# A change to a kernel

A Trainium2 kernel in raw Bass. Each change is traced through the code before it is run; then its result is given, and at the end why.

## The inputs

From the reference program:

~~~python
D_MODEL = 1024
BATCH = 1
SEQ = 512
DEPTH = 2
DEC_BATCH = 1
DEC_SEQ = 32
PAST_LEN = 256
CHUNK = 64
Q_BLOCK = 128
H_A = 4
D_A = D_MODEL // 16
DV_A = 2 * D_A
ATT_WIDTH = H_A * DV_A
H_M = 4
D_M = D_MODEL // 16
ML_WIDTH = H_M * D_M
CONV_CH = D_MODEL // 4
CONV_K = 3
MIX_WIDTH = ATT_WIDTH + ML_WIDTH + CONV_CH
H_X = 4
D_X = D_MODEL // H_X
N_MEM = 256
D_FF = -(-8 * D_MODEL // (3 * 256)) * 256
NUM_BUCKETS = 32
MAX_DISTANCE = 128
EPS = 1e-6
IN_WIDTHS = (H_A * 2 * D_A, H_A * 2 * D_A, H_A * DV_A, ML_WIDTH, ML_WIDTH, ML_WIDTH, ML_WIDTH, H_M, H_M, CONV_CH, CONV_CH, CONV_CH)
IN_COLS = sum(IN_WIDTHS)
kernel_name = 'hybrid_streaming_encoder_step'
~~~

The reference program's inputs, by name, type and shape:

~~~text
x_prompt: float32 [1, 512, 1024]
x_sample: float32 [1, 32, 1024]
mem_prompt: float32 [1, 256, 1024]
cache_att_k: float32 [2, 1, 256, 4, 128]
cache_att_v: float32 [2, 1, 256, 4, 128]
cache_mem_k: float32 [2, 1, 256, 4, 256]
cache_mem_v: float32 [2, 1, 256, 4, 256]
state_mlstm_C: float32 [2, 1, 4, 64, 64]
state_mlstm_n: float32 [2, 1, 4, 64]
state_mlstm_m: float32 [2, 1, 4]
state_conv: float32 [2, 1, 2, 256]
norm_mix: float32 [2, 1024]
w_in: float32 [2, 1024, 3336]
mlstm_gate_bias: float32 [2, 2, 4]
conv_w: float32 [2, 3, 256]
lambda_params: float32 [2, 4, 64]
norm_att_heads: float32 [2, 512]
norm_mlstm_heads: float32 [2, 256]
w_out: float32 [2, 1024, 1024]
norm_cross: float32 [2, 1024]
w_cq: float32 [2, 1024, 1024]
w_ck: float32 [2, 1024, 1024]
w_cv: float32 [2, 1024, 1024]
w_co: float32 [2, 1024, 1024]
norm_ffn: float32 [2, 1024]
w_gate: float32 [2, 1024, 2816]
w_up: float32 [2, 1024, 2816]
w_down: float32 [2, 2816, 1024]
rel_bias: float32 [32, 4]
norm_final: float32 [1024]
~~~

## The kernel

This version passes the check below. Parts that the changes do not touch are left out, as marked.

~~~python
import math
from contextlib import ExitStack
import concourse.bass as bass
import numpy as np
from concourse import mybir
F32 = mybir.dt.float32
F32R = mybir.dt.float32r
I32 = mybir.dt.int32
ALU = mybir.AluOpType
ACT = mybir.ActivationFunctionType
AX = mybir.AxisListType
P = 128
D = 1024
KT = D // P
SEQ, DEC, PAST, N_MEM = 512, 32, 256, 256
DEPTH = 2
T = SEQ + DEC
HALF = T // 2
HALVES = ((0, HALF), (HALF, T))
H_A, D_A, DV_A = 4, 64, 128
H_M, D_M, L_M = 4, 64, 64
NC_M = SEQ // L_M + 1
TM = NC_M * L_M
HC = H_M * NC_M
H_X, D_X = 4, 256
D_FF = 2816
FT = D_FF // P
FFH = FT // 2
EPS = 1e-6
MASKED = -1e30
BIAS_SCALE = 8.0
NQ = SEQ // P
OFF = {}
# ... lines 34 to 36 left out
    OFF[_n] = _at
    _at += _w
ML_FILL = [("qa", 1), ("ka", 1)]
ATT_FILL = [("va", 1), ("ck", 0), ("cv", 0), ("qa", 2), ("ka", 2), ("va", 2), ("qa", 3), ("ka", 3), ("va", 3),
            ("ck", 1), ("cv", 1), ("ck", 2), ("cv", 2), ("ck", 3), ("cv", 3), ("ck", 4), ("ck", 5)]
CROSS_FILL = [[("cq", 2), ("cq", 3), ("cv", 4), ("cv", 5)], [("cq", 4), ("cq", 5), ("ck", 6), ("ck", 7)],
              [("cq", 6), ("cq", 7), ("cv", 6), ("cv", 7)], []]
FINISHED = (4, 5, 0, 1, 2, 3)
KORD = (0, 1, 4, 5, 6, 7, 2, 3)
C_ID, C_ANTI, C_BLK, C_MASK, C_SEL, C_CHUNK, C_HOT = 0, 128, 256, 384, 448, 704, 713
C_ALL = C_HOT + 640
RAW, LA = 3, 1
NHL = LA + 1
# ... lines 50 to 70 left out
def build_units():
    units, tiles, steps = [], [], []
    def tile(kind, j):
        if kind in ("ml", "gates", "o", "b", "c", "h", "qa", "ka", "va"):
            name, jj = (("mq", "mk", "mv")[j // 2], j % 2) if kind == "ml" else (kind, j)
            parts, m = [("w_in", 0, KT, OFF[name] + P * jj, 0)], 8 if kind == "gates" else P
        elif kind in ("down0", "down1"):
            f = int(kind[-1])
            parts, m = [("w_down", f * FFH, 6, P * j, 0), ("w_down", f * FFH + 6, FFH - 6, P * j, 6)], P
        else:
            parts, m = [("w_" + kind, 0, KT, P * j, 0)], P
        out = []
        for n, (w, r0, nk, c0, k0) in enumerate(parts):
            units.append(dict(w=w, r0=r0, nk=nk, c0=c0, m=m, k0=k0, tile=len(tiles), slot=len(tiles) % 2,
                              first=n == 0, last=n == len(parts) - 1, kind=kind, j=j))
            cut = [0, nk] if kind in ("ck", "cv", "down0", "down1") else [0, KT - 1, KT] if (kind, j) in (("out", 0), ("out", 1)) else \
                [0, 2, 5, KT] if (kind, j) in (("gates", 0), ("cq", 0), ("gate", 0)) else [0, nk // 2, nk]
            out += [("unit", (len(units) - 1, a, b)) for a, b in zip(cut, cut[1:])]
        tiles.append((kind, j, len(units) - 1))
        return out
    def weave(phases, fill):
        items = []
        for f in fill:
            items += [(f, 0)] if f[0] in ("ck", "cv") else [(f, 0), (f, 1)]
        made, done = {}, 0
        for n, (before, behind) in enumerate(phases):
            steps.extend(before)
            upto = round((n + 1) * len(items) / len(phases))
            for f, half in items[done:upto]:
                if half == 0:
                    made[f] = tile(*f)
                steps.append(made[f][half])
                if f[0] == "ck" and f[1] % 2:
                    steps.append(("mk_turn", f[1] // 2))
            done = upto
            steps.extend(behind)
    steps.append(("pads", 0))
    gates = tile("gates", 0)
    steps.extend([gates[0], ("norm_sum", 0), gates[1], ("norm", 0), gates[2]])
    between = {0: [("params", 0)], 1: [("rows_scan", 0)], 2: [("rows_last", 0)], 3: [("rows_carry", 0)],
               4: [("rows_turn", 0)], 5: [("lam", 0)]}
    for n in range(6):
        steps.extend(tile("ml", n))
        steps.extend(between[n])
    for n in range(2):
        steps.extend(tile("o", n))
    ml = []
    for b in range(3):
        ml += [([(step, b)], []) for step in ("ml_score", "ml_turn", "ml_state", "ml_floor", "ml_out")]
    ml[-1][1].append(("a_turn", 0))
    weave(ml, [("c", 0), ("h", 0), ("b", 0), ("c", 1), ("h", 1), ("b", 1), ("qa", 0), ("ka", 0), ("va", 0)] + ML_FILL)
    jobs = [(h, i) for h in range(H_A) for i in range(NQ + 1)]
    phases = []
    finish = {0: [("f_square", 4)], 1: [("f_sum", 4)], 2: [("f_scale", 4), ("f_square", 5)], 3: [("f_sum", 5)], 4: [("f_scale", 5)]}
    for n in range(len(jobs) + 3):
        ph, behind = [], []
# ... lines 127 to 144 left out
        phases[(NQ + 1) * (H_A - 1) + n][0].append(("f_split", k))
    weave(phases[:-1], ATT_FILL)
    steps.extend(phases[-1][0])
    o0, o1 = tile("out", 0), tile("out", 1)
    steps.extend([o0[0], ("f_sum", H_A - 1), ("f_scale", H_A - 1), o1[0], ("f_split", KORD[-1]), o0[1], o1[1], ("stat", ("out", 0))])
    def residual(kind, m0=0):
        for m in range(m0, KT):
            steps.extend(tile(kind, m))
            if m and kind != "down0":
                steps.append(("stat", (kind, m - 1)))
        if kind != "down0":
            steps.append(("stat", (kind, KT - 1)))
    residual("out", 2)
    q0 = tile("cq", 0)
    steps.extend([q0[0], ("norm_sum", 1), q0[1], ("norm", 1), q0[2]])
    jobs = [(h, i) for h in range(H_X) for i in range(NQ + 1)]
    phases = []
    for n in range(len(jobs) + 3):
        ph = []
        if 2 <= n < len(jobs) + 2:
            ph.append(("x_prob", jobs[n - 2]))
        if n >= 3 and jobs[n - 3][1] == NQ:
            ph += [("x_mix", (jobs[n - 3][0], 0)), ("x_mix", (jobs[n - 3][0], 1))]
        if 1 <= n <= len(jobs):
            ph.append(("x_soft", jobs[n - 1]))
        if n < len(jobs):
            if jobs[n][1] == 0:
                ph.append(("x_keys", jobs[n][0]))
            ph.append(("x_score", jobs[n]))
        phases.append((ph, []))
    steps.extend(tile("cq", 1))
    at = 0
    for h in range(H_X):
        n = (NQ + 1) if h < H_X - 1 else len(phases) - at
        weave(phases[at:at + n], CROSS_FILL[h])
        at += n
    residual("co")
    g0 = tile("gate", 0)
    steps.extend([g0[0], ("norm_sum", 2), g0[1], ("norm", 2), g0[2]])
    for f in range(2):
# ... lines 185 to 187 left out
            steps.extend(tile("up", f * FFH + m))
        residual(f"down{f}")
    return units, tiles, steps
def banks_of(kind, j):
    banks = {"params": (0,), "norm_sum": (2,), "norm": (2, 3), "rows_last": (1,), "rows_carry": (2,), "rows_turn": (0,),
             "ml_score": (0, 1, 2, 3), "ml_turn": (0, 1, 2, 3), "ml_state": (0, 1, 2, 3), "ml_floor": (0,),
             "ml_out": (0, 1, 2, 3), "a_turn": (0, 1, 2, 3), "a_score": (0, 1), "a_prob": (2,), "a_mix": (3,),
             "mk_turn": (3,), "f_sum": (2,), "f_scale": (2, 3), "x_keys": (3,), "x_prob": (2,), "x_mix": (2, 3)}
    if kind == "x_score":
        return (job(j) % 2,)
    return banks.get(kind, ())
def job(j):
    return (NQ + 1) * j[0] + j[1]
class Plan:
    def __init__(self):
        self.units, self.tiles, self.steps = build_units()
        self.tile_of = {(k, j): (n, u) for n, (k, j, u) in enumerate(self.tiles)}
        self.slot_freed, freed = [], [0, 0]
        for n, (kind, _, _) in enumerate(self.tiles):
# ... lines 207 to 210 left out
        for kind, j in self.steps:
# ... lines 212 to 215 left out
PLAN = Plan()
SUMS = [step for step in PLAN.steps if step[0] in ("norm_sum", "f_sum")]
INS = ["x_prompt", "x_sample", "mem_prompt", "cache_att_k", "cache_att_v", "cache_mem_k", "cache_mem_v",
# ... lines 219 to 221 left out
OUTS = [("y_prompt", (1, SEQ, D)), ("y_sample", (1, DEC, D)),
# ... lines 223 to 229 left out
EVEN_ODD = ((0, D_M), (D_M, P))
def ml_blocks(b):
    return [(b, c) for c in range(NC_M - 1)] if b < 2 else [(0, NC_M - 1), (1, NC_M - 1)]
def att_shape(i):
    return (P, P * i, P * (i + 1)) if i < NQ else (DEC, SEQ, PAST + DEC)
def hybrid_streaming_encoder_step(nc, dram, out):
    ctx = ExitStack()
    with ctx:
        ctx.enter_context(nc.allow_non_contiguous_dma(reason="a few short rows of parameters and states"))
        def sb(name, shape, dt=F32):
            return ctx.enter_context(nc.sbuf_tensor(name, shape, dt))
        def sem(name):
            return ctx.enter_context(nc.semaphore(name))
# ... lines 243 to 245 left out
        raw = sb("raw", [P, RAW, KT, P])
        w_hi = sb("w_hi", [P, NHL, KT, P], F32R)
        w_lo = sb("w_lo", [P, NHL, KT, P], F32R)
# ... lines 249 to 287 left out
        def region(name, shape, dt=F32, at=None):
            words = int(np.prod(shape[1:]))
            if at is None:
                at = top[0]
                top[0] += (words + 7) // 8 * 8
            assert at + words <= size, (name, at + words, size)
            return nc.alloc_sbuf_tensor_at(name, shape, dt, offset=base + 4 * at)
        FW = FFH * T
        mkT = region("mkT", [P, KT, N_MEM])
        mv = region("mv", [P, 2, D])
# ... lines 298 to 366 left out
        def bank(name):
            return ctx.enter_context(nc.psum_tensor(name, [P, 512], F32))
        proj = [[bank(f"proj{s}{h}") for h in range(2)] for s in range(2)]
        wk = [bank(f"work{b}") for b in range(4)]
        raw_in = [sem(f"raw_in{r}") for r in range(RAW)]
        split_hi, split_lo = sem("split_hi"), sem("split_lo")
        unit_done = sem("unit_done")
        slot_free = [sem(f"slot_free{s}") for s in range(2)]
# ... lines 375 to 394 left out
        k_stored, mk_stored, mv_stored = sem("k_stored"), sem("mk_stored"), sem("mv_stored")
# ... lines 396 to 398 left out
        sems = [*raw_in, split_hi, split_lo, unit_done, *slot_free, *full, *free, params_in, bias_in, rows_spread, root_ready, xn_hi_s, xn_lo_s, xg_hi_s, xg_lo_s, sq_ready, sq_added, head_sq, pads_set,
                o_sig, biased, ls_in, ls_out, scan_done, carry_done, gate_in, gate_exp, diag_done, conv_done, lam_sums,
                lam_exp, lam_done, ml_exp, ml_dec, ml_h, *past_in, a_neg, a_exp, a_ready, *xmem_in, x_negd, x_exp, x_ready,
                xo_hi_s, hid_in, g_act_s, hid_hi_s, hid_lo_s, k_stored, mk_stored, mv_stored, *v_stored, stored, own_dve,
                own_act]
        units, tiles, steps = PLAN.units, PLAN.tiles, PLAN.steps
        def mixers_stored(e):
            e.wait_ge(stored, 16 * 10)
            e.wait_ge(k_stored, 32 * H_A)
            for r in range(2):
                e.wait_ge(v_stored[r], 32 * (H_A // 2))
        def head_tile(k):
            return att_o[:, k, :] if k < H_A else mq[:, k - H_A, 0:T] if k < 6 else oc[:, k - 6, :]
        def next_operand(name):
            return {"out": (g_cross, xg_hi, xg_lo), "co": (g_ffn, xg_hi, xg_lo), "down1": (g_next, xn_hi, xn_lo)}[name]
        def stat_at(j):
            return KT * ("out", "co", "down1").index(j[0]) + j[1]
        def splits_next(n, a, b):
            return b == units[n]["nk"] if (units[n]["kind"], units[n]["j"]) == ("out", 1) else a == 0
        def memory_stored(e):
            e.wait_ge(mk_stored, 16 * H_X)
            e.wait_ge(mv_stored, 16)
        def token_sums(pe, bank, x, columns):
            n = columns.shape[-1]
            for t in range(NQ):
                nc.tensor.matmul(bank[:, n * t:n * t + n], x[:, P * t:P * t + P], columns, start=True, stop=True)
            return nc.tensor.matmul(bank[0:DEC, n * NQ:n * NQ + n], x[:, SEQ:T], columns, start=True, stop=True)
        def inverse_root(v, settle, n):
            x, w, r = ms[:, 0:n], ms_work[:, 0:n], root[:, 0:n]
            settle(v.tensor_scalar(w.bitcast(I32), x.bitcast(I32), 1, None, ALU.logical_shift_right))
            settle(v.tensor_scalar(r.bitcast(I32), w.bitcast(I32), -1, 0x5F3759DF, ALU.mult, ALU.add))
            for step in range(3):
                settle(v.tensor_tensor(w, x, r, ALU.mult))
                settle(v.scalar_tensor_tensor(out=w, in0=w, scalar=-0.5, in1=r, op0=ALU.mult, op1=ALU.mult))
                last = v.scalar_tensor_tensor(out=r, in0=w, scalar=1.5, in1=r, op0=ALU.add, op1=ALU.mult)
                if step < 2:
                    settle(last)
            return last
        def tile_full(e, kind, j):
            e.wait_ge(unit_done, PLAN.tile_of[kind, j][1] + 1)
        def tile_read(e, kind, j):
            n = PLAN.tile_of[kind, j][0]
            e.wait_ge(slot_free[n % 2], PLAN.slot_freed[n])
        def bank_full(e, kind, j, b):
            e.wait_ge(full[b], PLAN.fills[kind, j, b])
        def bank_read(e, kind, j, b):
            e.wait_ge(free[b], PLAN.fills[kind, j, b])
        def banks_free(e, kind, j):
            for b in banks_of(kind, j):
                if PLAN.filled_before[kind, j][b]:
                    e.wait_ge(free[b], PLAN.filled_before[kind, j][b])
# ... lines 450 to 452 left out
        with nc.Block() as block:
# ... lines 454 to 514 left out
            def _(dve):
# ... lines 516 to 542 left out
                for k in range(KT):
                    dve.wait_ge(p_mh, k + 1)
                    nc.vector.tensor_tensor(mem_lo[:, k, :], proj[k % 2][1][:, 0:N_MEM], mem_hi[:, k, :].bitcast(F32), ALU.subtract).then_inc(p_ml, 1)
                for h in range(H_A):
                    dve.wait_ge(p_bm, h + 1)
                    nc.vector.tensor_scalar(bias8[:, h, :], proj[h % 2][0][:], BIAS_SCALE, None, ALU.mult).then_inc(p_bc, 1)
                dve.wait_ge(p_bc, H_A)
                nc.vector.memset(bias8[0:64, :, SEQ - 64:SEQ], MASKED)
        nc.all_engine_barrier()
        with nc.Fori(0, DEPTH) as L:
            with nc.Block() as block:
                @block.sync
                def _(sp):
                    def load(dst, src, s):
                        sp.dma_start(dst, src).then_inc(s, 16)
                    def weights(n):
                        if n < len(units):
                            u, r = units[n], n % RAW
                            if n >= RAW:
                                sp.wait_ge(split_lo, n - RAW + 1)
                            w = of(u["w"]).rearrange("l (k p) n -> p (l k) n", p=P)
                            load(raw[:, r, 0:u["nk"], 0:u["m"]], w[:, u["r0"]:u["r0"] + u["nk"], u["c0"]:u["c0"] + u["m"]], raw_in[r])
                    def of(name):
                        return dram[name][bass.ds(L, 1)]
                    def to(name):
                        return out[name][bass.ds(L, 1)]
                    def load_past(h):
                        r = h % 2
                        load(past_k[:, r], of("cache_att_k").rearrange("l b (t p) h d -> p (l b t) h d", p=P)[:, :, h, :], past_in[r])
                        load(past_v[:, r], of("cache_att_v").rearrange("l b (t p) h d -> p (l b t) h d", p=P)[:, :, h, :], past_in[r])
                    def load_memory(h):
                        r = h % 2
                        load(xk_raw[:, r], of("cache_mem_k").rearrange("l b (t p) h d -> p (l b t) h d", p=P)[:, :, h, :], xmem_in[r])
                        load(xv[:, r], of("cache_mem_v").rearrange("l b (t p) h d -> p (l b t) h d", p=P)[:, :, h, :], xmem_in[r])
# ... lines 577 to 594 left out
                    for kind, j in steps:
                        if kind == "unit":
# ... lines 597 to 600 left out
                                    weights(RAW + k)
                            if a == 0:
                                weights(n + LA + RAW)
                            if b < u["nk"]:
                                continue
                            if u["kind"] == "out" and u["j"] == 0:
                                sp.wait_ge(xn_lo_s, KT)
# ... lines 608 to 619 left out
                                    load(to("p_conv").rearrange("l b j (k p) -> p (l b j) k", p=P)[:, :, k], u_out[:, k, 0, :], stored)
                                    load(to("s_conv").rearrange("l b j (k p) -> p (l b j) k", p=P)[:, :, k], u_out[:, k, 1, :], stored)
                                n_stored += 4
                            if u["kind"] == "cv" and u["j"] == KT - 1:
                                tile_read(sp, "cv", KT - 1)
                                tile_read(sp, "cv", KT - 2)
                                load(to("p_mem_v").rearrange("l b (t p) h d -> p (l b t) (h d)", p=P), mv[:], mv_stored)
                        elif kind == "rows_turn":
                            sp.wait_ge(carry_done, 1)
# ... lines 629 to 664 left out
                def _(pe):
                    mm, tp = nc.tensor.matmul, nc.tensor.transpose
                    def operand(u, k):
# ... lines 668 to 675 left out
                        if kind in ("cq", "gate", "up"):
                            if (kind, u["j"]) in (("cq", 0), ("gate", 0)):
                                pe.wait_ge(xg_lo_s, (0 if kind == "cq" else KT) + kk + 1)
                            return xg_hi[:, kk, :], xg_lo[:, kk, :]
                        if kind in ("down0", "down1"):
                            if u["j"] == 0:
                                pe.wait_ge(hid_lo_s, u["r0"] - u["k0"] + kk + 1)
                            return hid_hi[:, kk, :], hid_lo[:, kk, :]
                        if (kind, u["j"]) == ("out", 0):
                            pe.wait_ge(xn_lo_s, KORD.index(kk) + 1)
                        return xn_hi[:, kk, :], xn_lo[:, kk, :]
                    def project(n, k_from, k_to):
                        u = units[n]
                        kind, t = u["kind"], u["tile"]
                        if k_from == 0:
                            pe.wait_ge(split_lo, n + 1)
                            if u["first"] and t >= 2:
                                pe.wait_ge(slot_free[t % 2], PLAN.slot_freed[t - 2])
                        for n_k in range(k_from, k_to):
                            k = KORD[n_k] if kind == "out" else n_k
                            xh, xl = operand(u, k)
                            wh, wl = w_hi[:, n % NHL, k, :], w_lo[:, n % NHL, k, :]
                            first, final = u["first"] and n_k == 0, u["last"] and n_k == u["nk"] - 1
                            pb = proj[u["slot"]]
                            if kind == "cv":
                                for tt in range(2):
                                    o, c = pb[tt][:, 0:P], slice(P * tt, P * tt + P)
                                    mm(o, xl[:, c], wh, start=first, stop=False)
                                    mm(o, xh[:, c], wl, start=False, stop=False)
                                    last = mm(o, xh[:, c], wh, start=False, stop=final)
# ... lines 706 to 761 left out
                            def spread(bank, q, more):
                                if j < 2:
                                    return mm(bank[:, 0:w], const[0:HC, C_SEL + P * j:C_SEL + P * j + P],
                                              diag[:, q, 0:8, :], start=True, stop=not more)
                                for n in range(2):
                                    last = mm(bank[:, L_M * n:L_M * n + L_M], const[0:HC, C_SEL + P * n:C_SEL + P * n + P],
                                              diag[:, q, 8, :], start=True, stop=not more)
                                    if more:
                                        last = mm(bank[:, L_M * n:L_M * n + L_M], ident, const[:, C_MASK:C_MASK + L_M],
                                                  start=False, stop=True)
                                return last
# ... lines 773 to 778 left out
                                    tile_read(pe, "ml", n)
# ... lines 780 to 827 left out
                            tile_read(pe, "va", h)
                            tile_read(pe, "ka", h)
                            tile_read(pe, "qa", h)
# ... lines 831 to 877 left out
                            tile_read(pe, "ck", 2 * j)
                            tile_read(pe, "ck", 2 * j + 1)
# ... lines 880 to 897 left out
                            tile_read(pe, "cq", 2 * h)
                            tile_read(pe, "cq", 2 * h + 1)
# ... lines 900 to 923 left out
                def _(act):
                    af = nc.scalar.activation
                    own = [0]
                    def settle(ins):
                        own[0] += 1
                        ins.then_inc(own_act, 1)
                        act.wait_ge(own_act, own[0])
                    def split(n):
                        if n < len(units):
                            act.wait_ge(raw_in[n % RAW], 16 * (n // RAW + 1))
                            if n >= NHL:
                                act.wait_ge(unit_done, n - NHL + 1)
                            u = units[n]
                            if u["kind"] == "gates":
                                src = raw[:, n % RAW, :, 0:8].rearrange("p k (q h) -> p k q h", q=2)
                                dst = w_hi[:, n % NHL, :, 0:64].rearrange("p k (q h) -> p k q h", q=2)[:, :, :, 0:H_M]
                                for q in range(2):
                                    last = af(dst[:, :, q, :], src[:, :, q, :], ACT.Copy)
                                last.then_inc(split_hi, 1)
                            else:
                                af(w_hi[:, n % NHL, 0:u["nk"], :], raw[:, n % RAW, 0:u["nk"], :], ACT.Copy).then_inc(split_hi, 1)
                    def evacuate(n):
                        u = units[n]
                        kind, j = u["kind"], u["j"]
                        if not u["last"]:
                            return
                        if kind == "ck":
                            act.wait_ge(unit_done, n + 1)
                            af(mkT[:, j, :], proj[u["slot"]][0][:, 0:N_MEM], ACT.Copy).then_inc(slot_free[u["slot"]], 1)
                        elif kind == "cv":
                            act.wait_ge(unit_done, n + 1)
                            for tt in range(2):
                                af(mv[:, tt, P * j:P * j + P], proj[u["slot"]][tt][:, 0:P], ACT.Copy).then_inc(slot_free[u["slot"]], 1)
                        elif (kind, j) == ("o", 1):
                            tile_read(act, "o", 0)
                            tile_read(act, "o", 1)
                            af(mo[:], mo[:], ACT.Sigmoid).then_inc(o_sig, 1)
                        elif kind == "gate":
                            if j == 0:
                                memory_stored(act)
                            tile_read(act, "gate", j)
                            af(g_act[:, j % 2, :], g_act[:, j % 2, :], ACT.Silu).then_inc(g_act_s, 1)
                        elif kind == "up":
                            act.wait_ge(hid_in, j + 1)
                            af(hid_hi[:, j % FFH, :], hid[:, j % 2, :], ACT.Copy).then_inc(hid_hi_s, 1)
                    for n in range(LA):
                        split(n)
                    for kind, j in steps:
                        if kind == "unit":
                            n, a, b = j
                            if splits_next(n, a, b):
                                split(n + LA)
                            if b == units[n]["nk"]:
                                evacuate(n)
                        elif kind == "norm":
                            bank_full(act, kind, j, 2)
                            af(rstd[:, SEQ:T], wk[2][:, 0:DEC], ACT.Copy).then_inc(free[2], 1)
                            bank_full(act, kind, j, 3)
                            af(rstd[:, 0:SEQ], wk[3][:], ACT.Copy).then_inc(free[3], 1)
                        elif kind == "stat":
                            (name, k), g, hi, q = j, *next_operand(j[0])[:2], stat_at(j)
# ... lines 985 to 990 left out
                            else:
                                if k >= 3 or q >= KT:
                                    act.wait_ge(sq_added, (KT - 1) * (q // KT) + max(k - 2, 0))
                                af(sq[:, k % 2, :], xT[:, k, :], ACT.Square).then_inc(sq_ready, 1)
                            af(hi[:, k, :], xT[:, k, :], ACT.Copy, scale=g[:, k:k + 1]).then_inc(xg_hi_s, 1)
                        elif kind == "rows_scan":
                            act.wait_ge(ls_in, 1)
# ... lines 998 to 1068 left out
                                tile_full(act, "va", H_A - 1)
# ... lines 1070 to 1082 left out
                        elif kind == "x_prob":
# ... lines 1084 to 1086 left out
                            if h >= 2:
                                bank_full(act, "x_mix", (h - 2, 1), 2)
                            af(pT[:, h % 2, :, q0:q0 + m], wk[2][:, 0:2 * m].rearrange("p (t m) -> p t m", t=2), ACT.Copy).then_inc(free[2], 1)
                        elif kind == "x_mix":
                            k = 2 * j[0] + j[1]
                            if k == 0:
                                tile_full(act, "out", KT - 1)
                            bank_full(act, kind, j, 3)
                            af(xn_hi[:, k, 0:SEQ], wk[3][:, 0:SEQ], ACT.Copy).then_inc(xo_hi_s, 1)
                            bank_full(act, kind, j, 2)
                            af(xn_hi[:, k, SEQ:T], wk[2][:, 0:DEC], ACT.Copy).then_inc(xo_hi_s, 1)
                @block.vector
                def _(dve):
                    v = nc.vector
                    own = [0]
                    def settle(ins):
                        own[0] += 1
                        ins.then_inc(own_dve, 1)
                        dve.wait_ge(own_dve, own[0])
                    def split(n):
                        if n < len(units):
                            dve.wait_ge(split_hi, n + 1)
                            u, r, s = units[n], n % RAW, n % NHL
                            if u["kind"] == "gates":
                                for q in range(2):
                                    dst = slice(32 * q, 32 * q + H_M)
                                    last = v.tensor_tensor(w_lo[:, s, :, dst], raw[:, r, :, H_M * q:H_M * q + H_M],
                                                           w_hi[:, s, :, dst].bitcast(F32), ALU.subtract)
                                last.then_inc(split_lo, 1)
                            else:
                                v.tensor_tensor(w_lo[:, s, 0:u["nk"], :], raw[:, r, 0:u["nk"], :],
                                                w_hi[:, s, 0:u["nk"], :].bitcast(F32), ALU.subtract).then_inc(split_lo, 1)
                    def evacuate(n):
                        u = units[n]
                        kind, j, s = u["kind"], u["j"], u["slot"]
                        if not u["last"] or kind in ("ck", "cv"):
                            return
                        def scaled(dst, by=1.0, rows=slice(0, P)):
                            for h, (a, b) in enumerate(HALVES):
                                src = proj[s][h][rows, 0:HALF]
                                if by == 1.0:
                                    last = v.tensor_tensor(dst[:, a:b], src, rstd[rows, a:b], ALU.mult)
                                else:
                                    last = v.scalar_tensor_tensor(out=dst[:, a:b], in0=src, scalar=by, in1=rstd[rows, a:b],
                                                                  op0=ALU.mult, op1=ALU.mult)
                                last.then_inc(slot_free[s], 1)
                            return last
                        dve.wait_ge(unit_done, n + 1)
                        if kind == "gates":
                            for h, (a, b) in enumerate(HALVES):
                                v.tensor_tensor(gst[:, 0, a:b], proj[s][h][0:H_M, 0:HALF], rstd[0:H_M, a:b], ALU.mult)
                                v.tensor_tensor(gst[:, 1, a:b], proj[s][h][32:32 + H_M, 0:HALF], rstd[32:32 + H_M, a:b],
                                                ALU.mult).then_inc(slot_free[s], 1)
                            tile_read(dve, "gates", 0)
                            dve.wait_ge(bias_in, 16)
# ... lines 1142 to 1180 left out
                        elif kind == "b":
                            v.tensor_tensor(oc[:, j, 0:HALF], ybuf[:, 0:HALF], proj[s][0][:, 0:HALF], ALU.mult).then_inc(slot_free[s], 1)
                            k = SEQ - HALF
                            v.tensor_tensor(oc[:, j, HALF:SEQ], ybuf[:, HALF:SEQ], proj[s][1][:, 0:k], ALU.mult)
                            v.tensor_tensor(oc[:, j, SEQ:T], ybuf[:, SEQ + 2:T + 2], proj[s][1][:, k:HALF], ALU.mult).then_inc(slot_free[s], 1)
                            v.tensor_copy(u_out[:, j, 1, :], ubuf[:, T + 2:T + 4]).then_inc(conv_done, 1)
                        elif kind in ("out", "co", "down0", "down1"):
                            for h, (a, b) in enumerate(HALVES):
                                v.tensor_tensor(xT[:, j, a:b], xT[:, j, a:b], proj[s][h][:, 0:HALF], ALU.add).then_inc(slot_free[s], 1)
                        elif kind == "gate":
                            if j == 0:
                                memory_stored(dve)
                            scaled(g_act[:, j % 2, :])
                        elif kind == "up":
                            scaled(hid[:, j % 2, :])
                            tile_read(dve, "up", j)
                            dve.wait_ge(g_act_s, j + 1)
                            v.tensor_tensor(hid[:, j % 2, :], hid[:, j % 2, :], g_act[:, j % 2, :], ALU.mult).then_inc(hid_in, 1)
                            dve.wait_ge(hid_hi_s, j + 1)
                            v.tensor_tensor(hid_lo[:, j % FFH, :], hid[:, j % 2, :], hid_hi[:, j % FFH, :].bitcast(F32), ALU.subtract).then_inc(hid_lo_s, 1)
                    def roots(kind, j, width, heads):
                        n = (NQ + 1) * heads
                        m = n - heads
                        v.tensor_scalar(ms[:, 0:m], wk[2][:, 0:m], 1.0 / width, EPS, ALU.mult, ALU.add)
                        v.tensor_scalar(ms[0:DEC, m:n], wk[2][0:DEC, m:n], 1.0 / width, EPS, ALU.mult, ALU.add).then_inc(free[2], 1)
                        bank_read(dve, kind, j, 2)
                        inverse_root(v, settle, n).then_inc(root_ready, 1)
                    for n in range(LA):
                        split(n)
                    for kind, j in steps:
                        if kind == "unit":
                            n, a, b = j
                            if splits_next(n, a, b):
                                split(n + LA)
                            if b == units[n]["nk"]:
                                evacuate(n)
                        elif kind == "pads":
# ... lines 1218 to 1252 left out
                            def scan(path, op):
                                for n, (a, b) in enumerate(zip(path, path[1:])):
                                    d = 1 << n
                                    v.tensor_copy(rows[:, b, 0:d], rows[:, a, 0:d])
                                    settle(v.tensor_tensor(rows[:, b, d:L_M], rows[:, a, d:L_M], rows[:, a, 0:L_M - d], op))
# ... lines 1258 to 1262 left out
                            def at(o, c):
                                return rown[:, o:o + HC].rearrange("o (h c) -> o h c", c=NC_M)[:, :, c]
# ... lines 1265 to 1338 left out
                            def update(n, before, after, final):
                                for e, (a, b) in enumerate(EVEN_ODD):
                                    for x, bk, c in ((0, e, slice(L_M * n, L_M * n + L_M)), (1, 2 + e, slice(n, n + 1))):
                                        if before is None:
                                            last = v.tensor_copy(after[x][a:b], wk[bk][a:b, c])
                                        else:
                                            last = v.scalar_tensor_tensor(out=after[x][a:b], in0=before[x][a:b], scalar=dec[a:b, n:n + 1],
                                                                          in1=wk[bk][a:b, c], op0=ALU.mult, op1=ALU.add)
                                        if final:
                                            last.then_inc(free[bk], 1)
                                if not final:
                                    settle(last)
# ... lines 1351 to 1420 left out
                        elif kind == "f_scale":
                            g = g_att[:, j:j + 1] if j < H_A else g_ml[:, j - H_A:j - H_A + 1]
                            for b, (c0, c1) in ((2, (SEQ, T)), (3, (0, SEQ))):
                                bank_full(dve, kind, j, b)
                                x = head_tile(j)[:, c0:c1]
                                v.scalar_tensor_tensor(out=x, in0=x, scalar=g, in1=wk[b][:, 0:c1 - c0], op0=ALU.mult, op1=ALU.mult).then_inc(free[b], 1)
                        elif kind == "f_split":
                            dve.wait_ge(xn_hi_s, KORD.index(j) + 1)
                            v.tensor_tensor(xn_lo[:, j, :], head_tile(j), xn_hi[:, j, :].bitcast(F32), ALU.subtract).then_inc(xn_lo_s, 1)
                        elif kind == "x_keys":
                            bank_full(dve, kind, j, 3)
                            v.tensor_copy(xkT[:, j % 2], wk[3][:].rearrange("p (d t) -> p d t", d=2)).then_inc(free[3], 1)
                        elif kind == "x_score":
                            m, b, r = att_shape(j[1])[0], job(j) % 2, job(j) % 3
                            bank_full(dve, kind, j, b)
                            settle(v.tensor_reduce(x_max[0:m, r:r + 1], wk[b][0:m, 0:N_MEM], AX.X, ALU.max))
                            v.tensor_scalar(x_neg[0:m, r:r + 1], x_max[0:m, r:r + 1], -(D_X ** -0.5), None, ALU.mult).then_inc(x_negd, 1)
                        elif kind == "x_soft":
                            m, b, r = att_shape(j[1])[0], job(j) % 2, job(j) % 3
# ... lines 1440 to 1442 left out
                        elif kind == "x_mix":
                            k = 2 * j[0] + j[1]
                            dve.wait_ge(xo_hi_s, 2 * k + 1)
                            v.tensor_tensor(xn_lo[:, k, 0:SEQ], wk[3][:, 0:SEQ], xn_hi[:, k, 0:SEQ].bitcast(F32), ALU.subtract).then_inc(free[3], 1)
                            dve.wait_ge(xo_hi_s, 2 * k + 2)
                            v.tensor_tensor(xn_lo[:, k, SEQ:T], wk[2][:, 0:DEC], xn_hi[:, k, SEQ:T].bitcast(F32), ALU.subtract).then_inc(free[2], 1)
            for s in sems:
                nc.gpsimd.sem_clear(s)
            nc.all_engine_barrier()
        names = ("e_sum", "e_own", "e_root", "e_xg", "e_t", "e_y", "e_out")
        e_sum, e_own, e_root, e_xg, e_t, e_y, e_out = (sem(n) for n in names)
        with nc.Block() as block:
            @block.scalar
            def _(act):
                for k in range(KT):
                    if k >= 2:
                        act.wait_ge(e_t, k - 1)
                    nc.scalar.activation(y_tmp[:, k % 2, :], xT[:, k, :], ACT.Copy, scale=g_next[:, k:k + 1]).then_inc(e_xg, 1)
            @block.tensor
            def _(pe):
                token_sums(pe, wk[2], ssum, ones[:, 0:1]).then_inc(e_sum, 1)
                for k in range(KT):
                    pe.wait_ge(e_xg, k + 1)
                    if k >= 2:
                        pe.wait_ge(e_y, k - 1)
                    for t in range(NQ):
                        nc.tensor.transpose(proj[k % 2][0][:, P * t:P * t + P], y_tmp[:, k % 2, P * t:P * t + P], ident)
                    nc.tensor.transpose(wk[k % 2][0:DEC, 0:P], y_tmp[:, k % 2, SEQ:T], ident).then_inc(e_t, 1)
# ... lines 1471 to 1474 left out
                def settle(ins):
                    own[0] += 1
                    ins.then_inc(e_own, 1)
                    dve.wait_ge(e_own, own[0])
# ... lines 1479 to 1490 left out
            def _(sp):
                for n in range(2):
                    sp.wait_ge(e_y, KT // 2 * (n + 1))
                    c = slice(D // 2 * n, D // 2 * (n + 1))
                    sp.dma_start(out["y_prompt"].rearrange("o (t p) d -> p (o t) d", p=P)[:, :, c], y_st[:, 0:NQ, c]).then_inc(e_out, 16)
                    sp.dma_start(out["y_sample"][0][:, c], y_st[0:DEC, NQ, c]).then_inc(e_out, 16)
                sp.wait_ge(e_out, 64)
def kernel(**inputs):
# ... lines 1499 to 1505 left out
    for name, a in given.items():
        arrays[f"in_{name}"] = a
        dram[name] = nc.dram_tensor(f"in_{name}", a.shape, mybir.dt.from_np(a.dtype), kind="ExternalInput").ap()
    dram["by_distance"] = nc.dram_tensor("by_distance", (H_A, 640), F32).ap()
    for name, shape in OUTS:
        out[name] = nc.dram_tensor(f"out_{name}", shape, F32, kind="ExternalOutput").ap()
# ... lines 1512 to 1515 left out
~~~

## The check

Each version is built for the chip and then run in the instruction-level simulator with its race detector on. The run must end, and the outputs must be finite and agree with the reference within bounds. A version can fail by a data race, a semaphore race, a deadlock, NaN or inf, wrong values, a read of memory that it has not written, or a refusal by the build. The simulator fills memory that was never written with NaN and refuses most reads of bytes that still belong to an earlier tile.

## Change 1, to the kernel above

~~~diff
--- before.py
+++ after.py
@@ -37,10 +37,11 @@
     OFF[_n] = _at
     _at += _w
 ML_FILL = [("qa", 1), ("ka", 1)]
-ATT_FILL = [("va", 1), ("ck", 0), ("cv", 0), ("qa", 2), ("ka", 2), ("va", 2), ("qa", 3), ("ka", 3), ("va", 3),
-            ("ck", 1), ("cv", 1), ("ck", 2), ("cv", 2), ("ck", 3), ("cv", 3), ("ck", 4), ("ck", 5)]
-CROSS_FILL = [[("cq", 2), ("cq", 3), ("cv", 4), ("cv", 5)], [("cq", 4), ("cq", 5), ("ck", 6), ("ck", 7)],
-              [("cq", 6), ("cq", 7), ("cv", 6), ("cv", 7)], []]
+ATT_FILL = [("va", 1), ("ck", 0), ("ck", 1), ("qa", 2), ("ka", 2), ("va", 2), ("qa", 3), ("ka", 3), ("va", 3),
+            ("cv", 0), ("ck", 2), ("ck", 3), ("cv", 1), ("ck", 4)]
+TAIL_FILL = [("ck", 5)]
+CROSS_FILL = [[("cq", 2), ("cq", 3), ("cv", 2)], [("cq", 4), ("cq", 5), ("ck", 6), ("ck", 7)],
+              [("cq", 6), ("cq", 7), ("cv", 3)]]
 FINISHED = (4, 5, 0, 1, 2, 3)
 KORD = (0, 1, 4, 5, 6, 7, 2, 3)
 C_ID, C_ANTI, C_BLK, C_MASK, C_SEL, C_CHUNK, C_HOT = 0, 128, 256, 384, 448, 704, 713
@@ -77,21 +78,28 @@
         elif kind in ("down0", "down1"):
             f = int(kind[-1])
             parts, m = [("w_down", f * FFH, 6, P * j, 0), ("w_down", f * FFH + 6, FFH - 6, P * j, 6)], P
+        elif kind == "cv":
+            parts, m = [("w_cv", 0, KT // 2, 2 * P * j, 0), ("w_cv", KT // 2, KT // 2, 2 * P * j, KT // 2)], 2 * P
         else:
             parts, m = [("w_" + kind, 0, KT, P * j, 0)], P
         out = []
         for n, (w, r0, nk, c0, k0) in enumerate(parts):
             units.append(dict(w=w, r0=r0, nk=nk, c0=c0, m=m, k0=k0, tile=len(tiles), slot=len(tiles) % 2,
                               first=n == 0, last=n == len(parts) - 1, kind=kind, j=j))
-            cut = [0, nk] if kind in ("ck", "cv", "down0", "down1") else [0, KT - 1, KT] if (kind, j) in (("out", 0), ("out", 1)) else \
+            cut = [0, nk] if kind in ("ck", "down0", "down1", "cv") else [0, KT - 1, KT] if (kind, j) in (("out", 0), ("out", 1)) else \
                 [0, 2, 5, KT] if (kind, j) in (("gates", 0), ("cq", 0), ("gate", 0)) else [0, nk // 2, nk]
+            if kind == "co" and j < 2:
+                cut = [0, 2, 4, 6, KT]
+            if (kind, j) == ("out", 0):
+                cut = [0, 3, KT - 1, KT]
             out += [("unit", (len(units) - 1, a, b)) for a, b in zip(cut, cut[1:])]
         tiles.append((kind, j, len(units) - 1))
         return out
+    turn = []
     def weave(phases, fill):
         items = []
         for f in fill:
-            items += [(f, 0)] if f[0] in ("ck", "cv") else [(f, 0), (f, 1)]
+            items += [(f, 0)] if f[0] == "ck" else [(f, 0), (f, 1)]
         made, done = {}, 0
         for n, (before, behind) in enumerate(phases):
             steps.extend(before)
@@ -100,10 +108,12 @@
                 if half == 0:
                     made[f] = tile(*f)
                 steps.append(made[f][half])
-                if f[0] == "ck" and f[1] % 2:
-                    steps.append(("mk_turn", f[1] // 2))
+                steps.extend(turn)
+                turn[:] = [("mk_turn", f[1] // 2)] if f[0] == "ck" and f[1] % 2 else []
             done = upto
             steps.extend(behind)
+        steps.extend(turn)
+        turn[:] = []
     steps.append(("pads", 0))
     gates = tile("gates", 0)
     steps.extend([gates[0], ("norm_sum", 0), gates[1], ("norm", 0), gates[2]])
@@ -116,7 +126,7 @@
         steps.extend(tile("o", n))
     ml = []
     for b in range(3):
-        ml += [([(step, b)], []) for step in ("ml_score", "ml_turn", "ml_state", "ml_floor", "ml_out")]
+        ml += [([(step, b) for step in phase], []) for phase in (("ml_score",), ("ml_floor", "ml_turn"), ("ml_state",), ("ml_out",), ())]
     ml[-1][1].append(("a_turn", 0))
     weave(ml, [("c", 0), ("h", 0), ("b", 0), ("c", 1), ("h", 1), ("b", 1), ("qa", 0), ("ka", 0), ("va", 0)] + ML_FILL)
     jobs = [(h, i) for h in range(H_A) for i in range(NQ + 1)]
@@ -145,8 +155,10 @@
         phases[(NQ + 1) * (H_A - 1) + n][0].append(("f_split", k))
     weave(phases[:-1], ATT_FILL)
     steps.extend(phases[-1][0])
+    weave([([], []) for _ in TAIL_FILL], TAIL_FILL)
     o0, o1 = tile("out", 0), tile("out", 1)
-    steps.extend([o0[0], ("f_sum", H_A - 1), ("f_scale", H_A - 1), o1[0], ("f_split", KORD[-1]), o0[1], o1[1], ("stat", ("out", 0))])
+    steps.extend([("f_sum", H_A - 1), o0[0], ("f_scale", H_A - 1), o0[1], ("f_split", KORD[-1]), o1[0], o0[2], o1[1],
+                  ("stat", ("out", 0))])
     def residual(kind, m0=0):
         for m in range(m0, KT):
             steps.extend(tile(kind, m))
@@ -159,12 +171,13 @@
     steps.extend([q0[0], ("norm_sum", 1), q0[1], ("norm", 1), q0[2]])
     jobs = [(h, i) for h in range(H_X) for i in range(NQ + 1)]
     phases = []
-    for n in range(len(jobs) + 3):
+    for n in range(len(jobs) + 4):
         ph = []
         if 2 <= n < len(jobs) + 2:
             ph.append(("x_prob", jobs[n - 2]))
-        if n >= 3 and jobs[n - 3][1] == NQ:
-            ph += [("x_mix", (jobs[n - 3][0], 0)), ("x_mix", (jobs[n - 3][0], 1))]
+        for d in range(2):
+            if 0 <= n - 3 - d < len(jobs) and jobs[n - 3 - d][1] == NQ:
+                ph.append(("x_mix", (jobs[n - 3 - d][0], d)))
         if 1 <= n <= len(jobs):
             ph.append(("x_soft", jobs[n - 1]))
         if n < len(jobs):
@@ -173,12 +186,14 @@
             ph.append(("x_score", jobs[n]))
         phases.append((ph, []))
     steps.extend(tile("cq", 1))
-    at = 0
-    for h in range(H_X):
-        n = (NQ + 1) if h < H_X - 1 else len(phases) - at
-        weave(phases[at:at + n], CROSS_FILL[h])
-        at += n
-    residual("co")
+    for h in range(H_X - 1):
+        weave(phases[(NQ + 1) * h:(NQ + 1) * (h + 1)], CROSS_FILL[h])
+    rest = [ph for ph, _ in phases[(NQ + 1) * (H_X - 1):]]
+    o0, o1 = tile("co", 0), tile("co", 1)
+    for ph, part in zip(rest, (o0[0], o0[1], o1[0], o1[1], o0[2], o1[2], None, None, None)):
+        steps.extend(ph + ([part] if part else []))
+    steps.extend([o0[3], o1[3], ("stat", ("co", 0))])
+    residual("co", 2)
     g0 = tile("gate", 0)
     steps.extend([g0[0], ("norm_sum", 2), g0[1], ("norm", 2), g0[2]])
     for f in range(2):
@@ -413,11 +428,16 @@
             return {"out": (g_cross, xg_hi, xg_lo), "co": (g_ffn, xg_hi, xg_lo), "down1": (g_next, xn_hi, xn_lo)}[name]
         def stat_at(j):
             return KT * ("out", "co", "down1").index(j[0]) + j[1]
-        def splits_next(n, a, b):
-            return b == units[n]["nk"] if (units[n]["kind"], units[n]["j"]) == ("out", 1) else a == 0
+        def to_split(n, a, b):
+            pair = units[n]["kind"] in ("out", "co")
+            if pair and units[n]["j"] == 0 and b == KT:
+                return [n + LA + 1]
+            return [n + LA] if a == 0 and not (pair and units[n]["j"] == 1) else []
         def memory_stored(e):
             e.wait_ge(mk_stored, 16 * H_X)
             e.wait_ge(mv_stored, 16)
+        def wide(w):
+            return w.rearrange("p k c -> p (k c)").rearrange("p (k c) -> p k c", c=2 * P)
         def token_sums(pe, bank, x, columns):
             n = columns.shape[-1]
             for t in range(NQ):
@@ -561,7 +581,8 @@
                             if n >= RAW:
                                 sp.wait_ge(split_lo, n - RAW + 1)
                             w = of(u["w"]).rearrange("l (k p) n -> p (l k) n", p=P)
-                            load(raw[:, r, 0:u["nk"], 0:u["m"]], w[:, u["r0"]:u["r0"] + u["nk"], u["c0"]:u["c0"] + u["m"]], raw_in[r])
+                            dst = wide(raw[:, r]) if u["m"] > P else raw[:, r, 0:u["nk"], 0:u["m"]]
+                            load(dst, w[:, u["r0"]:u["r0"] + u["nk"], u["c0"]:u["c0"] + u["m"]], raw_in[r])
                     def of(name):
                         return dram[name][bass.ds(L, 1)]
                     def to(name):
@@ -601,7 +622,7 @@
                                     weights(RAW + k)
                             if a == 0:
                                 weights(n + LA + RAW)
-                            if b < u["nk"]:
+                            if b < u["nk"] or not u["last"]:
                                 continue
                             if u["kind"] == "out" and u["j"] == 0:
                                 sp.wait_ge(xn_lo_s, KT)
@@ -620,9 +641,9 @@
                                     load(to("p_conv").rearrange("l b j (k p) -> p (l b j) k", p=P)[:, :, k], u_out[:, k, 0, :], stored)
                                     load(to("s_conv").rearrange("l b j (k p) -> p (l b j) k", p=P)[:, :, k], u_out[:, k, 1, :], stored)
                                 n_stored += 4
-                            if u["kind"] == "cv" and u["j"] == KT - 1:
-                                tile_read(sp, "cv", KT - 1)
-                                tile_read(sp, "cv", KT - 2)
+                            if u["kind"] == "cv" and u["j"] == H_X - 1:
+                                tile_read(sp, "cv", H_X - 1)
+                                tile_read(sp, "cv", H_X - 2)
                                 load(to("p_mem_v").rearrange("l b (t p) h d -> p (l b t) (h d)", p=P), mv[:], mv_stored)
                         elif kind == "rows_turn":
                             sp.wait_ge(carry_done, 1)
@@ -698,8 +719,9 @@
                             first, final = u["first"] and n_k == 0, u["last"] and n_k == u["nk"] - 1
                             pb = proj[u["slot"]]
                             if kind == "cv":
+                                wh, wl = wide(w_hi[:, n % NHL])[:, k, :], wide(w_lo[:, n % NHL])[:, k, :]
                                 for tt in range(2):
-                                    o, c = pb[tt][:, 0:P], slice(P * tt, P * tt + P)
+                                    o, c = pb[tt][:, 0:2 * P], slice(P * tt, P * tt + P)
                                     mm(o, xl[:, c], wh, start=first, stop=False)
                                     mm(o, xh[:, c], wl, start=False, stop=False)
                                     last = mm(o, xh[:, c], wh, start=False, stop=final)
@@ -941,7 +963,8 @@
                                     last = af(dst[:, :, q, :], src[:, :, q, :], ACT.Copy)
                                 last.then_inc(split_hi, 1)
                             else:
-                                af(w_hi[:, n % NHL, 0:u["nk"], :], raw[:, n % RAW, 0:u["nk"], :], ACT.Copy).then_inc(split_hi, 1)
+                                nt = u["nk"] * u["m"] // P
+                                af(w_hi[:, n % NHL, 0:nt, :], raw[:, n % RAW, 0:nt, :], ACT.Copy).then_inc(split_hi, 1)
                     def evacuate(n):
                         u = units[n]
                         kind, j = u["kind"], u["j"]
@@ -953,7 +976,7 @@
                         elif kind == "cv":
                             act.wait_ge(unit_done, n + 1)
                             for tt in range(2):
-                                af(mv[:, tt, P * j:P * j + P], proj[u["slot"]][tt][:, 0:P], ACT.Copy).then_inc(slot_free[u["slot"]], 1)
+                                af(mv[:, tt, D_X * j:D_X * j + D_X], proj[u["slot"]][tt][:, 0:D_X], ACT.Copy).then_inc(slot_free[u["slot"]], 1)
                         elif (kind, j) == ("o", 1):
                             tile_read(act, "o", 0)
                             tile_read(act, "o", 1)
@@ -971,8 +994,8 @@
                     for kind, j in steps:
                         if kind == "unit":
                             n, a, b = j
-                            if splits_next(n, a, b):
-                                split(n + LA)
+                            for next_n in to_split(n, a, b):
+                                split(next_n)
                             if b == units[n]["nk"]:
                                 evacuate(n)
                         elif kind == "norm":
@@ -1114,8 +1137,9 @@
                                                            w_hi[:, s, :, dst].bitcast(F32), ALU.subtract)
                                 last.then_inc(split_lo, 1)
                             else:
-                                v.tensor_tensor(w_lo[:, s, 0:u["nk"], :], raw[:, r, 0:u["nk"], :],
-                                                w_hi[:, s, 0:u["nk"], :].bitcast(F32), ALU.subtract).then_inc(split_lo, 1)
+                                nt = u["nk"] * u["m"] // P
+                                v.tensor_tensor(w_lo[:, s, 0:nt, :], raw[:, r, 0:nt, :],
+                                                w_hi[:, s, 0:nt, :].bitcast(F32), ALU.subtract).then_inc(split_lo, 1)
                     def evacuate(n):
                         u = units[n]
                         kind, j, s = u["kind"], u["j"], u["slot"]
@@ -1210,8 +1234,8 @@
                     for kind, j in steps:
                         if kind == "unit":
                             n, a, b = j
-                            if splits_next(n, a, b):
-                                split(n + LA)
+                            for next_n in to_split(n, a, b):
+                                split(next_n)
                             if b == units[n]["nk"]:
                                 evacuate(n)
                         elif kind == "pads":
@@ -1446,8 +1470,7 @@
                             v.tensor_tensor(xn_lo[:, k, 0:SEQ], wk[3][:, 0:SEQ], xn_hi[:, k, 0:SEQ].bitcast(F32), ALU.subtract).then_inc(free[3], 1)
                             dve.wait_ge(xo_hi_s, 2 * k + 2)
                             v.tensor_tensor(xn_lo[:, k, SEQ:T], wk[2][:, 0:DEC], xn_hi[:, k, SEQ:T].bitcast(F32), ALU.subtract).then_inc(free[2], 1)
-            for s in sems:
-                nc.gpsimd.sem_clear(s)
+            nc.gpsimd.sem_clear(range(sems[0].num, sems[-1].num + 1))
             nc.all_engine_barrier()
         names = ("e_sum", "e_own", "e_root", "e_xg", "e_t", "e_y", "e_out")
         e_sum, e_own, e_root, e_xg, e_t, e_y, e_out = (sem(n) for n in names)
~~~

### Trace

1. Hunks in order.
- Fill lists: `cv` becomes 4 tiles, `TAIL_FILL` holds `("ck", 5)`, `CROSS_FILL` has three lists.
- `tile`: `cv` is two units of `nk=4`, `m=256`; new cuts for `co` 0/1 and `out` 0.
- `weave`: `cv` has two items; `mk_turn` (bank 3) is deferred by one item.
- `ml` phases: `ml_floor` (bank 0) moves before `ml_turn`.
- `out` 0/1 step order, with `f_sum`, `f_scale`, `f_split`.
- `x_mix` d=1 moves one phase later (banks 2, 3; `pT`, `xv`).
- `co` 0/1 are interleaved with head 3; operands `xn_hi`, `xn_lo`.
- `to_split` replaces `splits_next` (`split_hi`, `split_lo`, `unit_done`); `wide` is new.
- SP: load into `wide(raw)`, `not u["last"]`, `mv` store at `H_X - 1`.
- PE, ACT, DVE: `cv` 256 wide, `nt`.
- `sem_clear` over a range.

2. Wide `cv` shapes. `raw[:, r]` is [128, 8, 128]; `wide` views it as [128, 4, 256]. The source is 4 k-rows by 256 columns, so they match. `nt = 4*256//128 = 8` covers the whole slot; for `down` units `nt = nk`. `pb[tt][:, 0:256]` is 1 KiB, inside a 2 KiB bank. `start=first` holds only at unit 0, k=0, once per bank tt; unit 1 accumulates. The `mv` columns `256*j` for j=0..3 cover 1024. In `project`, k runs 0..3 for both units; the `cv` branch of `operand` is left out, so its use of `k0` cannot be read.

3. Do the splits stay in sequence? Call `out` 0 unit N. The order is f_sum, (N,0,3), f_scale, (N,3,7), f_split, (N+1,0,7), (N,7,8), (N+1,7,8). `to_split` gives N+1 at (N,0,3), nothing at (N+1,0,7), and N+2 at (N,7,8). ACT's split(N+2) waits for `unit_done >= N+1`, which PE raises at (N,7,8). That step needs `xn_lo_s` 8 from `f_split`, and `f_split` sits earlier in the DVE stream. Unit N+2 then splits N+3 at a=0. For `co`, unit M splits M+1 at (M,0,2) and M+2 at (M,6,8), and unit M finishes before M+1. The counts stay monotone and no cycle forms.

4. Deferred `mk_turn`. In `ATT_FILL`, turn 0 follows (`qa`,2) half 0 and turn 1 follows (`cv`,1) half 0. Turn 2 is flushed at the end of the tail weave. In `CROSS_FILL[1]` there are 6 items over 5 phases, `ck` 7 is last, and the flush places turn 3 after phase 9. All four are emitted. `tile_read(pe, "ck", 2j)` and `tile_read(pe, "ck", 2j+1)` wait on ACT evacuations that come earlier in the step list.

5. `x_mix` positions. Job (h,4) has index 5h+4, so d=0 lands in phase 5h+7 and d=1 in phase 5h+8: 7/8, 12/13, 17/18, 22/23. There are 24 phases, so `rest` holds phases 15..23, nine entries for nine parts. k=2h+d is still ascending, which keeps the `xo_hi_s` counts 2k+1 and 2k+2 valid. `pT[:, h % 2]` is rewritten by `x_prob` (h+2,0) in phase 5h+12, behind `bank_full(act, "x_mix", (h - 2, 1), 2)` from phase 5h+8. `cv` 2 completes in phases 0–4 and `cv` 3 by phase 14, ahead of head 3's mix in phase 22. `ck` 6 and 7 come in phases 8–9, before head 3 scores in phase 15.

6. Who orders `co`'s reads of `xn_lo`? The placement is:
- o0[0] (k 0,1) after phase 15, and o0[1] (k 2,3) after 16.
- o1[0] after 17, and o1[1] after 18.
- o0[2] (k 4,5) after 19, and o1[2] after 20.
- o0[3] (k 6,7) directly after phase 23.

The writer is DVE in `x_mix`: `v.tensor_tensor(xn_lo[:, k, 0:SEQ], ...).then_inc(free[3], 1)` and `xn_lo[:, k, SEQ:T] ... .then_inc(free[2], 1)`. The printed tail of `operand` waits only for `(kind, u["j"]) == ("out", 0)`, on `xn_lo_s`, which `x_mix` never increments. Lines 668 to 675 of `operand` are left out, and the diff does not touch them. The passing kernel also ran `co` 0 straight after the last `x_mix`, so it needed an ordering against `free[2]` and `free[3]` from some line. The two forms it can take are worked out in the next step.

7. The two forms.
- Keyed per kk, on mix (kk//2, kk%2) for j=0: k 0–3 need phases 7–13, k 4,5 need phases 17 and 18, and k 6,7 need phases 22 and 23. Each precedes its part in the PE stream. Each part of `co` 1 follows the `co` 0 part with the same k range, so it inherits those waits.
- One wait on the last mix (3,1) at the first k: PE would block after phase 15 on a mix that PE itself issues in phase 23, which is a deadlock.

From printed lines alone, k 0–3 are covered if `banks_free` precedes later PE uses: mix (1,1) in phase 13 is followed by `x_prob` on bank 2 in phase 14 and by `x_keys` 3 on bank 3 in phase 15. For k=5 (phase 18), bank 2 is reused in phase 19, but bank 3 is not reused until phase 22. So `xn_lo[:, 5, 0:SEQ]` is covered through DVE order: its write is issued before the `free[2]` write, and the Trainium skill, "PSUM — Partial Sum Buffer", states that VectorE queues are strict FIFO. For k=7 only the left-out lines can order the read. The cut points 2, 4, 6 match head boundaries, which fits a per-kk wait.

8. PSUM slots for `co`. o0 and o1 take opposite `proj` slots. o0 waits for `slot_free` of `cq` 7 and o1 for `cv` 3, whose evacuation gives two increments as before. Both tiles are issued by phase 14. The open accumulation groups sit in different banks.

9. `ml_floor` before `ml_turn`. The bank counters come from `PLAN.steps`, so bank 0's `full` and `free` counts follow the new order. Whether `ml_floor` reads something that `ml_turn` or `ml_state` writes lies in left-out lines on all engines.

10. SP. `weights(n + LA + RAW)` waits for `split_lo >= n+2`. At (N+1,0,7) this is N+3, meaning split(N+2), which is raised after (N,7,8) with no dependence on SP, since raw for N+2 was loaded earlier. The `mv` store fires only on the last unit of `cv` 3. `cv` 2 and `cv` 3 have tiles between them, and `cv` 0 and 1 were evacuated earlier by ACT, so `tile_read` on 3 and 2 covers all of `mv`.

11. `sem_clear(range(...))`. The list runs from `raw_in[0]` to `own_act`, and its order follows the visible allocation lines 371–395. Part of the allocation is left out, so whether the range covers every listed semaphore is not fully readable. The clear sits between the block's end and `all_engine_barrier()`. The Trainium skill does not say whether `sem_clear` accepts a range.

12. Weighing. No printed line gives a certain fault: shapes, split counts, slot waits and mix order all close. The open items are the `co` and `cv` branches of `operand`, the `ml_floor` move, and the range clear. The riskiest new access is `co` 0 reading `xn_lo[:, 4:6]` after phase 19, closed by DVE's `.then_inc(free[2], 1)` and the bank-2 reuse in phase 19. If a fault appears, a data race around `ml_floor` or `co` would most likely come first, with a deadlock from a single `co` wait next. The forecast is a pass.

Verdict before the run: it passes the check (chance of passing: 62 in 100).

### Result

The version passed the check.

## Why change 1 passed

A near version failed with a data race:

~~~text
RaceCondition: Single-core race (core 0)
WRITE(out_p_mem_v) without proper synchronization with prior op WRITE(out_p_mem_v) that updates mv_stored to 16, but this WRITE only waited on mv_stored >= 0. Both are SDMA packets (numbered per (queue, engine) ring, over the whole run, in the order their producers registered them): prior is packets on HWDGE queue of SP (qSPDynamicHW) engines 0,1,2,3,4,5,6,7,8,9,10,11,12,13,14,15 (#139 on engine 0); current is packets on HWDGE queue of SP (qSPDynamicHW) engines 0,1,2,3,4,5,6,7,8,9,10,11,12,13,14,15 (#141 on engine 0): same ring (engine 0), but no packet from #139 up to (not including) #141 car [cut]
[cut]
~~~

From that version to this one:

~~~diff
--- before.py
+++ after.py
@@ -191,5 +191,5 @@
     rest = [ph for ph, _ in phases[(NQ + 1) * (H_X - 1):]]
     o0, o1 = tile("co", 0), tile("co", 1)
-    for ph, part in zip(rest, (o0[0], o0[1], o0[2], o1[0], o1[1], o1[2], None, None, None)):
+    for ph, part in zip(rest, (o0[0], o0[1], o1[0], o1[1], o0[2], o1[2], None, None, None)):
         steps.extend(ph + ([part] if part else []))
     steps.extend([o0[3], o1[3], ("stat", ("co", 0))])
@@ -623,5 +623,5 @@
                             if a == 0:
                                 weights(n + LA + RAW)
-                            if b < u["nk"]:
+                            if b < u["nk"] or not u["last"]:
                                 continue
                             if u["kind"] == "out" and u["j"] == 0:
~~~

The easiest place to break was the store of `mv` on SP. The change makes each `cv` tile two units, each with `nk = 4` and `cut = [0, nk]`, so both reach `b == u["nk"]`. With only `if b < u["nk"]: continue`, both units of tile `("cv", 3)` pass `u["kind"] == "cv" and u["j"] == H_X - 1`, and `load(to("p_mem_v")..., mv[:], mv_stored)` is issued twice to the same bytes.

That is the near version's message: a WRITE(out_p_mem_v) that "only waited on mv_stored >= 0" behind one that brings `mv_stored` to 16, both on qSPDynamicHW, #139 and #141 on engine 0. The added `or not u["last"]` skips the first unit, so one store remains and `e.wait_ge(mv_stored, 16)` in `memory_stored` again means that this store has landed. In the original kernel each `cv` tile was one unit, so the store fired once. The other line that differs reorders the parts of `co` 0 and 1 and does not touch this store; under step 7's per-kk wait, the near order's `o0[2]` after phase 17 would block PE on mix (2,1), which PE itself issues in phase 18.

The message shows it for these two writes, and the Trainium skill, "DMA: Bandwidth & Descriptors", states the rule: a shared queue does not order two DMAs, the completion semaphore does, and two DMAs in flight on one semaphore can fill its count early. On a chip both stores would carry the same `mv`; the likely harm is 16 being reached while a store still reads `mv` (not run).

The trace in hindsight. Step 10 decided it: the store "fires only on the last unit of `cv` 3". Step 7 covers the k=5 write "through DVE order", by a wait on the increment of a later DVE instruction. The passing kernel relies on the same pattern, as in DVE's `split` for `gates`, where only `last.then_inc(split_lo, 1)` signals two writes. The PE wait on `free[2]` in phase 19 that this argument needs is not printed. Steps 2, 6, 7, 9 and 11 rested on left-out lines. The pass settles, for the simulator only, the `cv` use of `k0`, the `co` waits, the `ml_floor` move and the range clear.

To carry over. When a tile is split into several units, check every action keyed on `(kind, j)` at the end of a unit: it must be guarded by `u["last"]`, or a store and its semaphore increment are issued once per unit.
